# A change to a kernel

A Trainium2 kernel in raw Bass. Each change is traced through the code before it is run; then its result is given, and at the end why.

## The inputs

From the reference program:

~~~python
D_MODEL = 1024
BATCH = 1
SEQ = 256
DEPTH = 1
DEC_BATCH = 8
DEC_SEQ = 4
PAST_LEN = 2048
PAGE_SIZE = 128
HEAD_DIM = 64
ROPE_DIM = HEAD_DIM // 4
ROPE_THETA = 500000.0
SWA_Q_HEADS = 8
SWA_KV_HEADS = 2
SWA_WINDOW = 128
DIL_PAIRS = ((128, 1), (512, 4), (2048, 16))
DIL_KV_HEADS = 4
DIL_Q_HEADS = DIL_KV_HEADS * len(DIL_PAIRS)
DIL_MAX_WINDOW = 2048
MEM_TOKENS = 256
MEM_HEADS = 4
N_BRANCHES = 3
N_EXPERTS = 32
TOP_K = 4
D_FF = D_MODEL
SWIGLU_LIMIT = 7.0
SWIGLU_ALPHA = 1.702
BLOCK = 128
MOE_BLOCK = 128
RMS_EPS = 1e-5
IN_SPLITS = (SWA_Q_HEADS * HEAD_DIM, SWA_KV_HEADS * HEAD_DIM, SWA_KV_HEADS * HEAD_DIM,
             DIL_Q_HEADS * HEAD_DIM, DIL_KV_HEADS * HEAD_DIM, DIL_KV_HEADS * HEAD_DIM,
             MEM_HEADS * HEAD_DIM, N_BRANCHES * D_MODEL)
IN_WIDTH = sum(IN_SPLITS)
kernel_name = 'hybrid_swa_dilated_mem_moe_step'
_drawn_inputs = setup_inputs
def setup_inputs(seed: int = 0) -> dict:
    key = jax.random.key(seed)
    ks = jax.random.split(key, 26)
    f32 = jnp.float32
    def nrm(k, shape, scale):
        return jax.random.normal(k, shape, f32) * scale
    def gain(k, shape):
        return 1.0 + 0.05 * jax.random.normal(k, shape, f32)
    d = D_MODEL
    la = min(SWA_WINDOW, PAST_LEN)
    lb = min(DIL_MAX_WINDOW, PAST_LEN)
    kva = (DEPTH, DEC_BATCH, la, SWA_KV_HEADS, HEAD_DIM)
    kvb = (DEPTH, DEC_BATCH, lb, DIL_KV_HEADS, HEAD_DIM)
    kvm = (DEPTH, DEC_BATCH, MEM_TOKENS, MEM_HEADS, HEAD_DIM)
    wa = SWA_Q_HEADS * HEAD_DIM
    wb = DIL_KV_HEADS * HEAD_DIM
    wc = MEM_HEADS * HEAD_DIM
    return {
        'x_prompt': nrm(ks[0], (BATCH, SEQ, d), 1.0),
        'x_sample': nrm(ks[1], (DEC_BATCH, DEC_SEQ, d), 1.0),
        'cache_swa_k': nrm(ks[2], kva, 1.0),
        'cache_swa_v': nrm(ks[3], kva, 1.0),
        'cache_dil_k': nrm(ks[4], kvb, 1.0),
        'cache_dil_v': nrm(ks[5], kvb, 1.0),
        'cache_mem_k': nrm(ks[6], kvm, 1.0),
        'cache_mem_v': nrm(ks[7], kvm, 1.0),
        'mem_prompt': nrm(ks[8], (BATCH, MEM_TOKENS, d), 1.0),
        'norm_attn': gain(ks[9], (DEPTH, d)),
        'norm_mem': gain(ks[10], (DEPTH, d)),
        'w_in': nrm(ks[11], (DEPTH, d, IN_WIDTH), d ** -0.5),
        'w_mem_kv': nrm(ks[12], (DEPTH, d, 2 * wc), d ** -0.5),
        'sinks': nrm(ks[13], (DEPTH, SWA_Q_HEADS), 0.5),
        'w_br_a': nrm(ks[14], (DEPTH, wa, d), wa ** -0.5),
        'w_br_b': nrm(ks[15], (DEPTH, wb, d), wb ** -0.5),
        'w_br_c': nrm(ks[16], (DEPTH, wc, d), wc ** -0.5),
        'w_out': nrm(ks[17], (DEPTH, d, d), d ** -0.5),
        'norm_ffn': gain(ks[18], (DEPTH, d)),
        'w_router': nrm(ks[19], (DEPTH, d, N_EXPERTS), d ** -0.5),
        'b_router': nrm(ks[20], (DEPTH, N_EXPERTS), 0.01),
        'w_gate_up': nrm(ks[21], (DEPTH, N_EXPERTS, d, 2 * D_FF), d ** -0.5),
        'b_gate_up': nrm(ks[22], (DEPTH, N_EXPERTS, 2 * D_FF), 0.01),
        'w_down': nrm(ks[23], (DEPTH, N_EXPERTS, D_FF, d), D_FF ** -0.5),
        'b_down': nrm(ks[24], (DEPTH, N_EXPERTS, d), 0.01),
        'norm_final': gain(ks[25], (d,)),
    }
def setup_inputs(seed=0):
    import zlib
    import numpy as np
    out = dict(_drawn_inputs(seed))
    spreads = {}
    factors = {'sinks': 8.0, 'b_gate_up': 8.0, 'b_down': 8.0}
    for name, (base, spread) in spreads.items():
        noise = np.random.default_rng([zlib.crc32(name.encode()), seed]).standard_normal(out[name].shape)
        drawn = base * np.exp(spread * noise) if base else spread * noise
        out[name] = jnp.asarray(drawn.astype(out[name].dtype))
    for name, factor in factors.items():
        out[name] = (out[name] * factor).astype(out[name].dtype)
    return out
~~~

## The kernel

This version passes the check below. Parts that the changes do not touch are left out, as marked.

~~~python
from contextlib import ExitStack
import numpy as np
import concourse.bass as bass
from concourse import mybir
F32 = mybir.dt.float32
BF16 = mybir.dt.bfloat16
I32 = mybir.dt.int32
U32 = mybir.dt.uint32
ALU = mybir.AluOpType
ACT = mybir.ActivationFunctionType
AX = mybir.AxisListType
P = 128
D = 1024
KC = D // P
SEQ = 256
NB_S, NQ_S = 8, 4
NS = NB_S * NQ_S
PAST = 2048
HD = 64
NTOK = [P, P, NS]
ORDER = (2, 0, 1)
TOK0 = [0, P, 2 * P]
TT = SEQ + NS
WIN_A = 128
GROUPS = ((128, 1), (512, 4), (2048, 16))
NE = 32
TOPK = 4
BT = 64
NOV = (TT * TOPK) // BT
NBLK = NE + NOV
NGRP = 6
# ... lines 32 to 41 left out
def constants():
    cols, at = [], {}
    def put(name, a):
        a = np.asarray(a, np.float32).reshape(P, -1)
        at[name] = (sum(c.shape[1] for c in cols), a.shape[1])
# ... lines 47 to 60 left out
    before = new_i <= i[:, None]
# ... lines 62 to 72 left out
    half = HD // 8
    inv = np.float32(500000.0) ** (-np.arange(half, dtype=np.float32) / np.float32(half))
# ... lines 75 to 102 left out
def build(nc, d):
    es = ExitStack()
    with es:
# ... lines 106 to 117 left out
        cring = sb("cring", 2 * 2432)
# ... lines 119 to 122 left out
        pT = sb("pT", 2 * 512)
        stat = sb("stat", 256)
        params = sb("params", NPARAM)
        def const(name, n=P):
            a, w = CONST_AT[name]
            return cst[0:n, a:a + w]
        ident = const("ident")
# ... lines 130 to 148 left out
        x_v = x_tok.rearrange("p (t n) -> p t n", n=D)
        h_v = h_tok.rearrange("p (t n) -> p t n", n=D)
# ... lines 151 to 158 left out
        pT_n = probs[0:NS, 11 * P:14 * P].rearrange("p (c q) -> p c q", q=P)
# ... lines 160 to 165 left out
        bias_raw = [pT[:, 512 * i:512 * (i + 1)] for i in (0, 1)]
        bias_gu = mkv_tok[:, 0:1024].bitcast(BF16)
# ... lines 168 to 174 stand in the diff
        g_min, g_sig, u_clip, act = [cring[:, 192 + 512 * n:704 + 512 * n] for n in range(4)]
# ... lines 176 to 182 stand in the diff
        sel_d = cring[:, 3944:4040]
        ps = es.enter_context(nc.psum_tensor("ps", [P, 8 * 512], F32))
        def bank(i, n=1):
            return ps[:, i * 512:(i + n) * 512]
        names = """x0_in x1_in x2_in mem_in id_in cst_in params_in tail_self wblk0_in wblk1_in kc0_in kc1_in
        out_dma copy_dma v_self zeros sumsq root rstd ssum_ready hn_v hn_done tr_done tr_evicted proj_done
        proj_evicted rope_done gate_done gate_evicted gates_ready
        scores_done stat_ready exp_done p_ready pt_done pt_evicted pv_done o_evicted
        qw_ready kt_done ktv_evicted kta_evicted s_scores_b s_scores_done s_stat s_exp s_p_ready s_pt_done s_pt_evicted s_ptv_evicted
        s_pv_done s_ob_ready s_tok_done s_toka_evicted s_tokb_evicted s_ot_done osel_ready ehot_ready bias_split kc2_in kc3_in s_o_evicted br_done merged wout_done x2_done xtr_done xtr_evicted rt_done rt_evicted rsum_done mask_ready rank_done
# ... lines 193 to 199 stand in the diff
        W_QKV, W_MEM, W_GATE, W_BR = range(5), 5, range(6, 12), (12, 13)
        wblk_dmas = [4 if i in W_BR else 1 for i in range(14)]
        def wblk_ready(eng, i):
            eng.wait_ge(S[f"wblk{i % 2}_in"], 16 * sum(wblk_dmas[i % 2:i + 1:2]))
        def wait_wblk_used(eng, i):
            if i <= W_MEM:
                eng.wait_ge(S["proj_done"], min(3 * i + 3, 17))
            elif i in W_GATE:
# ... lines 208 to 227 left out
        norm_st = stat[:, 180:204]
# ... lines 229 to 274 left out
        SC_A = SP[:, 1536:1536 + 2 * NSM_A].rearrange("p (v n) -> p v n", n=NSM_A)
        PR_B = s_probs[:, 0:NSM_B]
# ... lines 277 to 287 stand in the diff
        OP_BC = bank(0, 4)
        OP_A = bank(6)
        def area(a, *shape):
            n = int(np.prod(shape))
            v = rt[:, a:a + n]
            if len(shape) == 2:
                return v.rearrange("p (a b) -> p a b", b=shape[1])
            if len(shape) == 3:
                return v.rearrange("p (a b c) -> p a b c", b=shape[1], c=shape[2])
            return v
        r_lg = area(2816, 3, NE)
        r_loc = area(0, 3, NE)
# ... lines 300 to 302 left out
        r_gm = area(296, 3, NE)
# ... lines 304 to 309 left out
        r_ove = area(1512, NE)
        r_base = area(1544, NE)
        r_cmp = area(1576, NOV, NE)
        r_exp = area(2152, NOV)
        r_tab = area(2170, NOV + NGRP).bitcast(I32)
        r_grp = area(2200, 4)
        r_top = area(2240, 3, 8)
        r_cut = area(2264, 3, NE)
        lT = area(2432, 384)
# ... lines 319 to 324 stand in the diff
        def kt_bank(g):
# ... lines 326 to 328 left out
        def evict_kt(eng, b, gi, copy, done):
            g = 5 * b + gi
            eng.wait_ge(S["kt_done"], g + 1)
            pieces, at = kt_group(cslot[b % 2], gi)
            n = len(pieces) * P
            copy(kTs2[b % 2][:, at:at + n], kt_bank(g)[:, 0:n]).then_inc(S[done], 1)
        @block.sync
        def _(sp):
            sp.dma_start(x_v[:, 0, :], d["x_prompt"][0, 0:P, :]).then_inc(S["x0_in"], 16)
            sp.dma_start(x_v[:, 1, :], d["x_prompt"][0, P:SEQ, :]).then_inc(S["x1_in"], 16)
            sp.dma_start(x_v[0:NS, 2, :], d["x_sample"].rearrange("b i n -> (b i) n")).then_inc(S["x2_in"], 16)
            sp.dma_start(ident, d["consts"][:, 0:P]).then_inc(S["id_in"], 16)
# ... lines 341 to 395 left out
            def store_new_kv():
# ... lines 397 to 399 left out
                for x, (a, b) in (("k", (0, 128)), ("v", (384, 512))):
                    sp.dma_start(d[f"swa_{x}_p"][0, 0].rearrange("r h n -> r (h n)"), kv[:, 1, a:b]).then_inc(S["out_dma"], 16)
                    sp.dma_start(d[f"swa_{x}_s"][0].rearrange("b r h n -> b r (h n)")[:, LA - NQ_S:, :],
                                    kv[0:NS, 2, a:b]).then_inc(S["out_dma"], 16)
                    outs += 2
                for x, (a, b) in (("k", (128, 384)), ("v", (512, 768))):
                    sp.dma_start(d[f"dil_{x}_p"][0, 0].rearrange("(t p) h n -> p t (h n)", p=P), kv[:, 0:2, a:b]).then_inc(S["out_dma"], 16)
                    sp.dma_start(d[f"dil_{x}_s"][0].rearrange("b r h n -> b r (h n)")[:, LB - NQ_S:, :],
                                    kv[0:NS, 2, a:b]).then_inc(S["out_dma"], 16)
                    outs += 2
                for x, a in (("k", 0), ("v", 256)):
                    sp.dma_start(d[f"mem_{x}_p"][0, 0].rearrange("(t p) h n -> p t (h n)", p=P),
                                    mkv[:, :, a:a + 256]).then_inc(S["out_dma"], 16)
# ... lines 413 to 461 left out
            def load_dyn(k, e):
                if k < 4:
                    src = d["w_gate_up"][0][bass.ds(e, 1), 256 * k:256 * (k + 1), :].rearrange("o (p c) n -> (o p) (c n)", c=2)
                else:
                    src = d["w_down"][0][bass.ds(e, 1), 512 * (k - 4):512 * (k - 3), :] \
                        .rearrange("o (p c) n -> (o p) (c n)", c=4)
                return sp.dma_start(ring[:, 2 * k * SLOT:2 * (k + 1) * SLOT], src).then_inc(pair_in[k], 16)
            def load_gate_up(b):
                for k in range(4):
                    sp.wait_ge(S["gu_used"], 8 * (b - 1) + 2 * k + 2)
                    load_pair(k, b)
            def load_down(b):
                sp.wait_ge(S["d_used"], 3 * (b - 1) + 2)
                load_pair(4, b)
                sp.wait_ge(S["y_done"], b)
                load_pair(5, b)
            load_gate_up(1)
            for b in range(2, NE):
                load_gate_up(b)
# ... lines 481 to 492 stand in the diff
                            load_dyn(k, e)
                        sp.wait_ge(S["y_done"], b)
                        for k in range(4, 6):
                            load_dyn(k, e)
            y_p = d["y_p"][0].rearrange("(t p) n -> p t n", p=P)
            for t in range(2):
# ... lines 499 to 506 stand in the diff
            pool.memset(aux[:, 4864:7072], 0.0).then_inc(S["zeros"], 1)
            pool.wait_ge(S["wblk0_in"], 16)
            pool.dma_start(mem_tok, d["mem_prompt"][0].rearrange("(t p) n -> p t n", p=P)).then_inc(S["mem_in"], 16)
            def load_bias(c):
                src = d["b_gate_up"][0][:, 512 * c:512 * c + 512]
                for part in range(3):
                    pool.dma_start(bias_raw[c % 2][NE * part:NE * part + NE, :], src).then_inc(S[f"bias{c % 2}_in"], 16)
# ... lines 514 to 529 left out
            pool.wait_ge(S["out_dma"], KV_OUT)
# ... lines 531 to 536 left out
            pool.wait_ge(S["rt_done"], 3)
# ... lines 538 to 543 stand in the diff
                act_e.activation(junk, src, ACT.Square, accum_out=norm_st[0:n_rows, col:col + 1]).then_inc(S["sumsq"], 1)
            def load_sqrt_table():
                act_e.activation(norm_st[:, 7:8], norm_st[:, 6:7], ACT.Sqrt)
            def roots(a, b, n_sumsq):
                act_e.wait_ge(S["sumsq"], n_sumsq)
                act_e.activation(norm_st[:, 8 + a:8 + b], norm_st[:, a:b], ACT.Sqrt, bias=norm_st[:, 6:7]).then_inc(S["root"], 1)
            act_e.wait_ge(S["v_self"], 2)
            load_sqrt_table()
            for t in range(3):
                act_e.wait_ge(S[f"x{t}_in"], 16)
                sumsq_and_scale(x_v[0:NTOK[t], t, :], None, NTOK[t], t, h_v[0:NTOK[t], t, :])
                roots(t, t + 1, t + 1)
            def scale_rows(src, dst, rows, n):
                act_e.activation(dst, src, ACT.Copy, scale=norm_st[0:rows, 16 + n:17 + n]).then_inc(S["hn_done"], 1)
# ... lines 558 to 594 left out
            for t in range(2):
                act_e.wait_ge(S["proj_done"], 16 + t)
                act_e.activation(mkv[:, t, :], bank(3 + t), ACT.Copy).then_inc(S["proj_evicted"], 1)
            gate_n = [0]
            def evict_gate():
# ... lines 600 to 602 left out
                act_e.activation(gT[:, m, :], bank(gate_bank(m))[:, 0:TT], ACT.Copy).then_inc(S["gate_evicted"], 1)
            def exps(u):
# ... lines 605 to 608 left out
                if br == "b":
                    act_e.activation(pr.rearrange("p n k -> p (n k)"), pr.rearrange("p n k -> p (n k)"), ACT.Exp,
                                     bias=st(u, 0, 1), accum_out=st(u, 1, 1)).then_inc(S["exp_done"], 1)
                    return
                src = unit_psum(u) if br == "c" else pr
                for j in range(4):
                    ins = act_e.activation(pr[:, j, :], src[:, j, :], ACT.Exp, bias=st(u, 0)[:, j:j + 1],
                                           accum_out=st(u, 1)[:, j:j + 1])
# ... lines 617 to 625 left out
            def evict_pt(u):
# ... lines 627 to 630 left out
                act_e.activation(dst, src, ACT.Copy).then_inc(S["pt_evicted"], 1)
            def evict_o(u):
# ... lines 633 to 635 left out
                tok = slice(TOK0[t], TOK0[t] + P)
# ... lines 637 to 680 left out
            for v in range(2):
                act_e.activation(PR_A[:, v, :], PR_A[:, v, :], ACT.Exp, bias=s_st[:, 2 + v:3 + v],
                                 accum_out=s_st[:, 6 + v:7 + v])
            act_e.activation(s_st[:, 8:10], s_st[:, 8:10], ACT.Exp)
            act_e.activation(PR_C, SC_C, ACT.Exp, bias=s_st[:, 1:2], accum_out=s_st[:, 5:6]).then_inc(S["s_exp"], 1)
# ... lines 686 to 700 left out
            act_e.activation(o_tok[:, P:2 * P], bank(5)[:, 0:P], ACT.Copy).then_inc(S["s_tokb_evicted"], 1)
# ... lines 702 to 708 left out
            for i, t in enumerate(ORDER):
# ... lines 710 to 719 left out
                act_e.activation(lT[:, TOK0[t]:TOK0[t] + r], bank(6)[:, TOK0[t]:TOK0[t] + r], ACT.Copy) \
# ... lines 721 to 723 left out
            def evict_rows(b):
                act_e.wait_ge(S["gath_done"], b + 1)
                act_e.activation(xg_sb, bank(6), ACT.Copy).then_inc(S["xg_evicted"], 1)
            def gate_sigmoid(b):
                act_e.wait_ge(S["g_ready"], b + 1)
                act_e.activation(g_sig, g_min, ACT.Sigmoid, scale=ALPHA).then_inc(S["sig_ready"], 1)
            def evict_at(b):
# ... lines 731 to 740 stand in the diff
                    act_e.wait_ge(S["sc_done"], 3 * n)
                    act_e.activation(selT, bank(selt_bank(n))[:, 0:TT], ACT.Copy).then_inc(S["selt_evicted"], 1)
                else:
                    act_e.activation(gateT, bank(4)[0:NE, 0:TT], ACT.Copy).then_inc(S["selt_evicted"], 1)
            evict_rows(0)
# ... lines 746 to 781 stand in the diff
                pieces, _, _ = tr_groups[g]
                v = tr_view(g)
                for j, src in enumerate(pieces):
                    n = src.shape[0]
                    ins = pe.transpose(v[:, j, :], src, ident[0:n, 0:n])
                ins.then_inc(S["tr_done"], 1)
            def k_rows(t, k):
                return slice(0, P) if t < 2 else slice(NS * (k % 4), NS * (k % 4) + NS)
# ... lines 790 to 849 left out
            def scores(u):
# ... lines 851 to 853 left out
                tok = slice(TOK0[t], TOK0[t] + P)
# ... lines 855 to 928 left out
            for b in range(NB_S):
# ... lines 930 to 937 left out
                first, last = b == 0, b == NB_S - 1
# ... lines 939 to 1038 left out
            pe.transpose(bank(6)[:, 0:P], o_tok[:, 0:P], ident).then_inc(S["s_ot_done"], 1)
# ... lines 1040 to 1069 left out
            def router(i):
                tok = slice(TOK0[ORDER[i]], TOK0[ORDER[i]] + NTOK[ORDER[i]])
# ... lines 1072 to 1081 left out
            def rank(t, others, own):
                out = bank(1 if t == 1 else 0)[:, t * NE:(t + 1) * NE]
                for n, t2 in enumerate(others):
                    pe.matmul(out, const("ones"), r_mask[:, t2, :], start=(n == 0), stop=False)
                if own:
                    return pe.matmul(out, const("tri"), r_mask[:, t, :], start=(not others), stop=True)
# ... lines 1088 to 1124 left out
            rank(0, (2,), True).then_inc(S["rank_done"], 1)
# ... lines 1126 to 1145 left out
            def gather(b):
                pe.wait_ge(S["sel_ready"], b + 1)
                if not isinstance(b, int) or b >= 1:
                    pe.wait_ge(S["xg_evicted"], b)
                for t in range(3):
                    n = NTOK[t]
                    for h in range(2):
                        ins = pe.matmul(bank(6)[64 * h:64 * h + 64, :], sel[0:n, t, :],
                                        h_v[0:n, t, h * 512:(h + 1) * 512], start=(t == 0), stop=(t == 2),
                                        skip_group_check=True)
                ins.then_inc(S["gath_done"], 1)
            def x_transposes(b):
                pe.wait_ge(S["xg_evicted"], b + 1)
                if not isinstance(b, int) or b >= 1:
                    pe.wait_ge(S["xt_ready"], b)
                for q in range(4):
                    rows = xg_sb[:, 256 * (q // 2):256 * (q // 2) + 256].rearrange("p (f c) -> p c f", c=2)[:, q % 2, :]
                    ins = pe.transpose(bank(7)[:, q * P:(q + 1) * P], rows, ident)
                ins.then_inc(S["xt_done"], 1)
# ... lines 1165 to 1178 stand in the diff
                if t == 0:
                    pe.wait_ge(S["selt_evicted"], n + 1)
                    if first:
# ... lines 1182 to 1196 stand in the diff
                if not isinstance(b, int) or b >= 2:
                    pe.wait_ge(S["act_ready"], b - 1)
                for k in range(KC):
                    if k % 2 == 0:
                        pe.wait_ge(pair_in[k // 2], 16 * b + 16)
                    for u in range(2):
                        for h in range(2):
                            a = k * SLOT + u * D + h * 512
                            ins = pe.matmul(bank(gu0 + u)[64 * h:64 * h + 64, :],
# ... lines 1206 to 1216 stand in the diff
                                        bias_gu[0:96, u * D + h * 512:u * D + (h + 1) * 512], start=False, stop=True,
                                        skip_group_check=True)
                ins.then_inc(S["gu_done"], 1)
            def a_transposes(b):
                pe.wait_ge(S["act_ready"], b + 1)
                if not isinstance(b, int) or b >= 1:
                    pe.wait_ge(S["at_evicted"], b)
                for q in range(4):
                    ins = pe.transpose(bank(4)[:, q * P:(q + 1) * P],
                                       act.rearrange("p (f c) -> p c f", c=4)[:, q, :], ident)
                ins.then_inc(S["at_done"], 1)
# ... lines 1228 to 1234 stand in the diff
                        pe.wait_ge(pair_in[4 + j // 2], 16 * b + 16)
                    for kk in (2 * j, 2 * j + 1):
                        for h in range(2):
                            a = (8 + j) * SLOT + (kk % 2) * D + h * 512
                            ins = pe.matmul(bank(5)[64 * h:64 * h + 64, :],
                                            aTe[:, kk % 4, (kk // 4) * 64:(kk // 4) * 64 + 64],
                                            ring[:, a:a + 512], start=(kk == 0), stop=(kk == KC - 1), skip_group_check=True)
                    ins.then_inc(S["d_used" if j < 3 else "y_done"], 1)
            def expert_hot(b):
                return e_hot[:, b, :]
            x_transposes(0)
            pe.wait_ge(S["bias_split"], 20)
            pe.wait_ge(S["ehot_ready"], 1)
            gate_up(0, 0, expert_hot(0))
            gather(1)
            x_transposes(1)
            pe.wait_ge(S["nov_ready"], 1)
            pe.matmul(bank(5)[:, 0:NE], r_novT[0:NE, :], const("tri", NE)[:, 0:NE], start=True, stop=True)
            pe.matmul(bank(5)[:, NE:2 * NE], r_novT[0:NE, :], const("tri_incl", NE)[:, 0:NE],
# ... lines 1254 to 1263 stand in the diff
                    x_transposes(b + 1)
# ... lines 1265 to 1294 stand in the diff
            told = {}
            def signal(ins, name):
# ... lines 1297 to 1299 left out
            def link(ins):
                chain[0] += 1
                ins.then_inc(S["v_self"], 1)
                v.wait_ge(S["v_self"], chain[0])
            def inverse_roots(a, b, n_root):
                ss, tmp, inv = norm_st[:, a:b], norm_st[:, 8 + a:8 + b], norm_st[:, 16 + a:16 + b]
# ... lines 1306 to 1357 left out
            for t in range(3):
# ... lines 1359 to 1362 left out
                for src, nh in ((q_tok[0:r, t, 0:1280], 20), (kv[0:r, t, 0:384], 6)):
                    hv = src.rearrange("p (h n) -> p h n", n=HD)
                    x1, x2 = hv[:, :, 0:8], hv[:, :, 8:16]
# ... lines 1366 to 1397 left out
            def unit_norm(u):
# ... lines 1399 to 1411 left out
                v.tensor_tensor(pr, pr, st(u, 2).unsqueeze(2).to_broadcast([P, 4, nk]), ALU.mult).then_inc(S["p_ready"], 1)
# ... lines 1413 to 1476 left out
            def add_wout(i, n):
# ... lines 1478 to 1481 left out
                xs = x_v[0:r, t, n * 512:(n + 1) * 512]
# ... lines 1483 to 1496 left out
            def choose(i):
# ... lines 1498 to 1505 left out
                if t == 2:
                    link(v.tensor_tensor(mask, lg, cut, ALU.not_equal))
                    v.tensor_scalar(mask, mask, const("valid")[:, 2:3], None, ALU.mult).then_inc(S["mask_ready"], 1)
# ... lines 1509 to 1532 left out
            v.tensor_tensor(sel[:, 0::2, :], const("iota_slot").unsqueeze(1).to_broadcast([P, 2, BT]),
                            r_loc[:, 0::2, 0:1].to_broadcast([P, 2, BT]), ALU.is_equal).then_inc(S["sel0_ready"], 1)
# ... lines 1535 to 1540 left out
            v.tensor_tensor(sel[:, 1, :], const("iota_slot"), r_loc[:, 1, 0:1].to_broadcast([P, BT]), ALU.is_equal) \
                .then_inc(S["sel_ready"], 1)
            def select(b):
                if b >= 1:
                    v.wait_ge(S["gath_done"], b)
                v.tensor_tensor(sel, const("iota_slot").unsqueeze(1).to_broadcast([P, 3, BT]),
                                r_loc[:, :, b:b + 1].to_broadcast([P, 3, BT]), ALU.is_equal).then_inc(S["sel_ready"], 1)
# ... lines 1548 to 1587 left out
            v.tensor_tensor(r_gm, r_gap, r_sum.unsqueeze(2).to_broadcast([P, 3, NE]), ALU.mult).then_inc(S["selg_ready"], 1)
# ... lines 1589 to 1602 left out
            vt = ecols[:, 4:7]
            cmp_e = bsel[0]
            link(v.memset(bcnt, float(NE)))
            link(v.memset(brow, float(NE * BT)))
            link(v.tensor_scalar(r_ove, r_ove, float(NE), None, ALU.add))
            link(v.tensor_tensor(r_cmp[0:1], r_ove[0:1, :].unsqueeze(1).to_broadcast([1, NOV, NE]),
                                 const("iota_ov", 1).unsqueeze(2).to_broadcast([1, NOV, NE]), ALU.subtract))
            link(v.tensor_scalar(r_cmp[0:1], r_cmp[0:1], float(NE), None, ALU.is_le))
            link(v.tensor_reduce(r_exp[0:1, :], r_cmp[0:1], AX.X, ALU.add))
# ... lines 1612 to 1658 stand in the diff
                    ins.then_inc(S["v_self"], 1)
                    v.wait_ge(S["v_self"], (b - NE) * per_block + (base + seen[0]))
                v.wait_ge(S["gath_done"], b)
                own(v.tensor_scalar(sel_d, r_g1.rearrange("p t e -> p (t e)"), brow, 0.0, ALU.subtract, ALU.max))
                own(v.scalar_tensor_tensor(sel_d, sel_d, float(BT), sel_d, ALU.is_le, ALU.mult))
                own(v.tensor_reduce(vt, sel_d.rearrange("p (t e) -> p t e", e=NE), AX.X, ALU.add))
                v.tensor_tensor(sel, const("iota_slot").unsqueeze(1).to_broadcast([P, 3, BT]),
                                vt.unsqueeze(2).to_broadcast([P, 3, BT]), ALU.is_equal).then_inc(S["sel_ready"], 1)
# ... lines 1667 to 1673 stand in the diff
                own(v.scalar_tensor_tensor(ecur2, bcnt, float(NE), bcnt, ALU.is_lt, ALU.mult))
                own(v.tensor_tensor(ecur, ecur, ecur2, ALU.add))
                own(v.tensor_scalar(bcnt, bcnt, 1.0, None, ALU.add))
                v.wait_ge(S["y_done"], b)
                v.tensor_scalar(sel_b[:, :], const("kmod", 96), ecur[0:96, :], None, ALU.is_equal) \
# ... lines 1679 to 1707 stand in the diff
_OUTS = [('y_p', (1, SEQ, D)), ('y_s', (NB_S, NQ_S, D)),
# ... lines 1709 to 1729 left out
    for name, shape in _OUTS:
# ... lines 1731 to 1734 left out
~~~

## The check

Each version is built for the chip and then run in the instruction-level simulator with its race detector on. The run must end, and the outputs must be finite and agree with the reference within bounds. A version can fail by a data race, a semaphore race, a deadlock, NaN or inf, wrong values, a read of memory that it has not written, or a refusal by the build. The simulator fills memory that was never written with NaN and refuses most reads of bytes that still belong to an earlier tile.

## Change 1, to the kernel above

~~~diff
--- before.py
+++ after.py
@@ -168,7 +168,7 @@
         b_dn = hT[0:NE, 0:D]
         gateT = hT[0:NE, D:D + TT]
         selT = cring[:, 4552:4552 + TT]
-        selg = pT[:, 0:3 * P].rearrange("p (t h s) -> p t h s", t=3, h=2)
+        selg = pT[:, 0:3 * P].rearrange("p (t s) -> p t s", t=3)
         e_hot = probs[0:96, 0:1024].bitcast(BF16).rearrange("p (e s) -> p e s", s=BT)
         rt = qT
         sel = cring[:, 0:192].rearrange("p (t s) -> p t s", s=BT)
@@ -176,7 +176,9 @@
         xTe = cring[:, 2240:2752].rearrange("p (q m) -> p q m", m=P)
         xg_sb = cring[:, 4040:4552]
         aTe = cring[:, 2752:3264].rearrange("p (q m) -> p q m", m=P)
-        y_sb = cring[:, 3264:3776]
+        y2 = [cring[:, 3264:3776], pT[:, 384:896]]
+        x2 = x_v[0:64, 2, 0:512]
+        g_final2 = x_v[0:64, 2, 512:1024]
         sel_b = cring[0:96, 3776:3808].bitcast(BF16)
         bsel = [cring[:, 3808 + 32 * n:3840 + 32 * n] for n in range(4)]
         ecols = cring[:, 3936:3944]
@@ -193,7 +195,7 @@
         sel0_ready cnt_done nov_ready ov_done ov_evicted gaps_ready gap_exp tables bdn_in bias0_in bias1_in wo0_in wo1_in
         sel_ready gath_done xg_evicted xt_done xt_ready gu_done g_ready sig_ready act_ready at_done at_evicted
         y_done y_evicted gu_used d_used selb_ready
-        gain_in selg_ready selt_done selt_evicted sc_done sc_added fin_done""".split()
+        gain_in selg_ready selt_done selt_evicted sc_done sc_added fin_done x2_split g2_in x2_sums""".split()
         S = {n: sem(n) for n in names}
         pair_in = [sem(f"pair{k}_in") for k in range(6)]
         block = es.enter_context(nc.Block())
@@ -277,11 +279,11 @@
         PR_C = s_probs[:, NSM_B:NSM_B + LM]
         PR_A = s_probs[:, NSM_B + LM:NSM_B + LM + 2 * NSM_A].rearrange("p (v n) -> p v n", n=NSM_A)
         def sc_bank(n, t):
-            if isinstance(n, int) and n < NE - 1:
+            if isinstance(n, int) and n < NPAIR:
                 return (6, 4, 6)[t]
             return (0, 2, 6)[t]
         def selt_bank(n):
-            return 6 if isinstance(n, int) and n == NE - 1 else 4
+            return 6 if isinstance(n, int) and n == NPAIR else 4
         def pt_chunk(c):
             return (pT_s[:, c, :].rearrange("p (u h x) -> p h u x", u=4, h=4),
                     bank(4 + c // 4 % 2)[:, P * (c % 4):P * (c % 4 + 1)].rearrange("p (h u x) -> p h u x", h=4, u=4))
@@ -319,6 +321,7 @@
         r_cnt = area(2214, 4)
         g_final = area(2400, D)
         KV_OUT = 16 * 10
+        NPAIR = NE // 2
         COUNT_AT = 8
         GATES_FIRST = 4
         GATES_IN_VALUES = (1, 3, 5)
@@ -481,12 +484,12 @@
                 load_down(b - 1)
                 if b == COUNT_AT:
                     sp.wait_ge(S["tables"], 1)
-                    n_blk = sp.value_load(r_tab[0:1, NOV:NOV + 1], min_val=NE, max_val=NBLK)
+                    n_pair = sp.value_load(r_tab[0:1, NOV:NOV + 1], min_val=NPAIR, max_val=NBLK // 2)
             load_down(NE - 1)
-            with sp.Fori(NE, NBLK, NGRP) as g:
-                with sp.If(g < n_blk):
+            with sp.Fori(NPAIR, NBLK // 2, NGRP // 2) as g:
+                with sp.If(g < n_pair):
                     for j in range(NGRP):
-                        b = g + j
+                        b = 2 * g + j
                         e = sp.value_load(r_tab[0:1, bass.ds(b - NE, 1)], min_val=0, max_val=NE - 1)
                         sp.wait_ge(S["gu_used"], 8 * b)
                         for k in range(4):
@@ -499,8 +502,10 @@
                 sp.wait_ge(S["fin_done"], t + 1)
                 sp.dma_start(y_p[:, t, :], x_v[:, t, :]).then_inc(S["out_dma"], 16)
             sp.wait_ge(S["fin_done"], 3)
-            sp.dma_start(d["y_s"].rearrange("b i n -> (b i) n"), x_v[0:NS, 2, :]).then_inc(S["out_dma"], 16)
-            sp.wait_ge(S["out_dma"], KV_OUT + 48)
+            for h in range(2):
+                sp.dma_start(d["y_s"].rearrange("b i n -> (b i) n")[:, 512 * h:512 * h + 512], x2[NS * h:NS * h + NS, :]) \
+                    .then_inc(S["out_dma"], 16)
+            sp.wait_ge(S["out_dma"], KV_OUT + 64)
             sp.wait_ge(S["copy_dma"], 16 * (2 * NB_S + 2))
         @block.gpsimd
         def _(pool):
@@ -538,6 +543,11 @@
             pool.dma_start(b_dn, d["b_down"][0]).then_inc(S["bdn_in"], 16)
             pool.wait_ge(S["tables"], 1)
             pool.dma_start(g_final, d["norm_final"].unsqueeze(0).to_broadcast([P, D])).then_inc(S["gain_in"], 16)
+            pool.wait_ge(S["x2_split"], 1)
+            for h in range(2):
+                pool.dma_start(g_final2[NS * h:NS * h + NS, :],
+                               d["norm_final"].unsqueeze(0)[:, 512 * h:512 * h + 512].to_broadcast([NS, 512])) \
+                    .then_inc(S["g2_in"], 16)
         @block.scalar
         def _(act_e):
             def sumsq_and_scale(src, dst, n_rows, col, junk):
@@ -731,10 +741,13 @@
                 act_e.wait_ge(S["at_done"], b + 1)
                 act_e.activation(aTe, bank(4)[:, :].rearrange("p (q m) -> p q m", m=P), ACT.Copy) \
                     .then_inc(S["at_evicted"], 1)
-            def evict_y(b):
+            def evict_y(b, pair, odd):
                 act_e.wait_ge(S["y_done"], b + 1)
-                act_e.wait_ge(S["sc_done"], 3 * b + 3)
-                act_e.activation(y_sb, bank(5), ACT.Copy).then_inc(S["y_evicted"], 1)
+                if odd == 0:
+                    act_e.wait_ge(S["sc_done"], 3 * pair + 3)
+                for h in range(2):
+                    act_e.activation(y2[h][64 * odd:64 * odd + 64, :], bank(5)[64 * h:64 * h + 64, :], ACT.Copy) \
+                        .then_inc(S["y_evicted"], 1)
             def evict_selt(n):
                 act_e.wait_ge(S["selt_done"], n + 1)
                 if not isinstance(n, int) or n >= 1:
@@ -746,36 +759,43 @@
             act_e.wait_ge(S["gaps_ready"], 1)
             act_e.activation(r_gap, r_gap, ACT.Exp).then_inc(S["gap_exp"], 1)
             evict_rows(1)
+            act_e.activation(x2[NS:2 * NS, :], x_v[0:NS, 2, 512:1024], ACT.Copy).then_inc(S["x2_split"], 1)
             for b in range(1, NE):
                 gate_sigmoid(b - 1)
-                evict_selt(b - 1)
+                if b % 2 == 1:
+                    evict_selt(b // 2)
                 evict_at(b - 1)
                 if b + 1 < NE:
                     evict_rows(b + 1)
                 else:
                     gate_sigmoid(b)
-                evict_y(b - 1)
+                evict_y(b - 1, (b - 1) // 2, (b - 1) % 2)
                 if b == COUNT_AT:
                     act_e.wait_ge(S["tables"], 1)
-                    n_blk = act_e.value_load(r_tab[0:1, NOV:NOV + 1], min_val=NE, max_val=NBLK)
+                    n_pair = act_e.value_load(r_tab[0:1, NOV:NOV + 1], min_val=NPAIR, max_val=NBLK // 2)
             evict_at(NE - 1)
-            evict_selt(NE - 1)
-            evict_selt(NE)
-            evict_y(NE - 1)
-            with act_e.Fori(NE, NBLK, NGRP) as g:
-                with act_e.If(g < n_blk):
+            evict_selt(NPAIR)
+            evict_y(NE - 1, NPAIR - 1, 1)
+            with act_e.Fori(NPAIR, NBLK // 2, NGRP // 2) as g:
+                with act_e.If(g < n_pair):
                     for j in range(NGRP):
-                        b = g + j
+                        b, pair = 2 * g + j, g + j // 2
                         evict_rows(b)
                         gate_sigmoid(b)
                         evict_at(b)
-                        evict_y(b)
-                        evict_selt(b + 1)
+                        evict_y(b, pair, j % 2)
+                        if j % 2 == 1:
+                            evict_selt(pair + 1)
             load_sqrt_table()
             for t in range(3):
-                act_e.wait_ge(S["sc_added"], 3 * n_blk + (t + 1))
-                sumsq_and_scale(x_v[0:NTOK[t], t, :], None, NTOK[t], t, h_v[0:NTOK[t], t, :])
-                roots(t, t + 1, 9 + t)
+                act_e.wait_ge(S["sc_added"], 3 * n_pair + (t + 1))
+                if t < 2:
+                    sumsq_and_scale(x_v[:, t, :], None, P, t, h_v[:, t, :])
+                    roots(t, t + 1, 9 + t)
+                else:
+                    act_e.activation(h_v[0:64, 2, 0:512], x2, ACT.Square, accum_out=norm_st[0:64, 3:4]).then_inc(S["sumsq"], 1)
+                    act_e.wait_ge(S["x2_sums"], 1)
+                    roots(t, t + 1, 9 + t)
         @block.tensor
         def _(pe):
             def transposes(g):
@@ -1165,14 +1185,13 @@
             def sel_transposes(n):
                 pe.wait_ge(S["selg_ready"], n + 1)
                 if not isinstance(n, int) or n >= 1:
-                    pe.wait_ge(S["sc_added"], 3 * n - 1 if selt_bank(n) == 4 else 3 * n)
+                    pe.wait_ge(S["sc_added"], 3 * n)
                 for t in range(3):
                     r, tok = NTOK[t], slice(TOK0[t], TOK0[t] + NTOK[t])
                     if isinstance(n, int) and n == 0:
                         ins = pe.transpose(bank(4)[0:NE, tok], r_gm[0:r, t, :], ident[0:r, 0:r])
                     else:
-                        ins = pe.transpose(bank(selt_bank(n))[:, tok], selg[0:r, t, :, :].rearrange("p h s -> p (h s)"),
-                                           ident[0:r, 0:r])
+                        ins = pe.transpose(bank(selt_bank(n))[:, tok], selg[0:r, t, :], ident[0:r, 0:r])
                 ins.then_inc(S["selt_done"], 1)
             def scatter(n, t):
                 first = isinstance(n, int) and n == 0
@@ -1182,15 +1201,18 @@
                         pe.wait_ge(S["bdn_in"], 16)
                         pe.wait_ge(S["ov_evicted"], 1)
                     else:
-                        pe.wait_ge(S["y_evicted"], n)
+                        pe.wait_ge(S["y_evicted"], 4 * n - 1)
                         pe.wait_ge(S["sc_added"], 3 * n)
                 elif t == 2 and sc_bank(n, 2) == sc_bank(n, 0):
                     pe.wait_ge(S["sc_added"], 3 * n + 1)
                 r, tok = NTOK[t], slice(TOK0[t], TOK0[t] + NTOK[t])
                 for h in range(2):
-                    half = slice(64 * h, 64 * h + 64)
-                    ins = pe.matmul(bank(sc_bank(n, t) + h)[0:r, :], gateT[:, tok] if first else selT[half, tok],
-                                    b_dn[:, 512 * h:512 * h + 512] if first else y_sb[half, :], start=True, stop=True)
+                    if t == 0 and h == 1 and not first:
+                        pe.wait_ge(S["y_evicted"], 4 * n)
+                    out = bank(sc_bank(n, t) + h)[0:r, :] if t < 2 else bank(sc_bank(n, t))[NS * h:NS * h + NS, :]
+                    ins = pe.matmul(out, gateT[:, tok] if first else selT[:, tok],
+                                    b_dn[:, 512 * h:512 * h + 512] if first else y2[h], start=True, stop=True,
+                                    skip_group_check=True)
                 ins.then_inc(S["sc_done"], 1)
             def gate_up(b, gu0, one_hot):
                 pe.wait_ge(S["xt_ready"], b + 1)
@@ -1206,11 +1228,11 @@
                                             xTe[:, k % 4, (k // 4) * 64:(k // 4) * 64 + 64], ring[:, a:a + 512],
                                             start=(k == 0), stop=False, skip_group_check=True)
                     ins.then_inc(S["gu_used"], 1)
-                    if isinstance(b, int) and b >= 1:
+                    if isinstance(b, int) and b % 2 == 1:
                         if k == 0:
-                            sel_transposes(b - 1)
+                            sel_transposes(b // 2)
                         elif k in (2, 4, 6):
-                            scatter(b - 1, k // 2 - 1)
+                            scatter(b // 2, k // 2 - 1)
                 for u in range(2):
                     for h in range(2):
                         ins = pe.matmul(bank(gu0 + u)[64 * h:64 * h + 64, :], one_hot,
@@ -1228,7 +1250,7 @@
             def down(b, j0, j1):
                 if j0 == 0:
                     if not isinstance(b, int) or b >= 1:
-                        pe.wait_ge(S["y_evicted"], b)
+                        pe.wait_ge(S["y_evicted"], 2 * b)
                     pe.wait_ge(S["at_evicted"], b + 1)
                 for j in range(j0, j1):
                     if j % 2 == 0:
@@ -1254,10 +1276,12 @@
                       start=True, stop=True).then_inc(S["ov_done"], 1)
             for b in range(1, NE):
                 gate_up(b, 2 * (b % 2), expert_hot(b))
-                pe.wait_ge(S["sc_added"], 3 * b - 1)
+                if b % 2 == 1:
+                    pe.wait_ge(S["sc_added"], 3 * (b // 2) + 2)
                 a_transposes(b - 1)
                 if b + 1 < NE:
-                    pe.wait_ge(S["sc_added"], 3 * b)
+                    if b % 2 == 1:
+                        pe.wait_ge(S["sc_added"], 3 * (b // 2) + 3)
                     gather(b + 1)
                 down(b - 1, 0, 2)
                 if b + 1 < NE:
@@ -1265,30 +1289,28 @@
                 down(b - 1, 2, 4)
                 if b == COUNT_AT:
                     pe.wait_ge(S["tables"], 1)
-                    n_blk = pe.value_load(r_tab[0:1, NOV:NOV + 1], min_val=NE, max_val=NBLK)
+                    n_pair = pe.value_load(r_tab[0:1, NOV:NOV + 1], min_val=NPAIR, max_val=NBLK // 2)
             a_transposes(NE - 1)
-            sel_transposes(NE - 1)
+            down(NE - 1, 0, 2)
+            sel_transposes(NPAIR)
+            down(NE - 1, 2, 4)
             for t in range(3):
-                down(NE - 1, t, t + 1)
-                scatter(NE - 1, t)
-            sel_transposes(NE)
-            down(NE - 1, 3, 4)
-            for t in range(3):
-                scatter(NE, t)
-            with pe.Fori(NE, NBLK, NGRP) as g:
-                with pe.If(g < n_blk):
+                scatter(NPAIR, t)
+            with pe.Fori(NPAIR, NBLK // 2, NGRP // 2) as g:
+                with pe.If(g < n_pair):
                     for j in range(NGRP):
-                        b = g + j
-                        pe.wait_ge(S["sc_added"], 3 * b + 3)
+                        b, pair = 2 * g + j, g + j // 2
+                        pe.wait_ge(S["sc_added"], 3 * pair + 3)
                         gather(b)
                         x_transposes(b)
                         pe.wait_ge(S["selb_ready"], b - (NE - 1))
                         gate_up(b, 0, sel_b[:, :])
                         a_transposes(b)
                         down(b, 0, 4)
-                        sel_transposes(b + 1)
-                        for t in range(3):
-                            scatter(b + 1, t)
+                        if j % 2 == 1:
+                            sel_transposes(pair + 1)
+                            for t in range(3):
+                                scatter(pair + 1, t)
         @block.vector
         def _(v):
             chain = [0]
@@ -1612,47 +1634,50 @@
             link(v.tensor_scalar(r_exp[0:1, :], r_exp[0:1, :], float(NE - 1), None, ALU.min))
             link(v.tensor_copy(r_tab[0:1, 0:NOV], r_exp[0:1, :]))
             for j in range(NOV // NGRP):
-                ins = v.tensor_scalar(r_grp[0:1, j:j + 1], r_ove[0:1, NE - 1:NE], float(NE + NGRP * j), float(NGRP),
+                ins = v.tensor_scalar(r_grp[0:1, j:j + 1], r_ove[0:1, NE - 1:NE], float(NE + NGRP * j), float(NGRP // 2),
                                       ALU.is_gt, ALU.mult)
             link(ins)
             link(v.tensor_reduce(r_grp[0:1, 3:4], r_grp[0:1, 0:3], AX.X, ALU.add))
-            link(v.tensor_scalar(r_grp[0:1, 3:4], r_grp[0:1, 3:4], float(NE), None, ALU.add))
+            link(v.tensor_scalar(r_grp[0:1, 3:4], r_grp[0:1, 3:4], float(NPAIR), None, ALU.add))
             signal(v.tensor_copy(r_tab[0:1, NOV:NOV + 1], r_grp[0:1, 3:4]), "tables")
-            def gate_select(n, rank, gate):
-                v.wait_ge(S["selt_done"], n)
+            def gate_select(pair, odd, rank, gate):
+                if odd == 0:
+                    v.wait_ge(S["selt_done"], pair + 1)
                 for t in range(3):
-                    ins = v.scalar_tensor_tensor(selg[:, t], const("iota_slot").unsqueeze(1).to_broadcast([P, 2, BT]),
-                                                 rank(t), gate(t).unsqueeze(2).to_broadcast([P, 2, BT]),
-                                                 ALU.is_equal, ALU.mult)
-                ins.then_inc(S["selg_ready"], 1)
+                    ins = v.scalar_tensor_tensor(selg[:, t, BT * odd:BT * odd + BT], const("iota_slot"), rank(t),
+                                                 gate(t).to_broadcast([P, BT]), ALU.is_equal, ALU.mult)
+                if odd == 1:
+                    ins.then_inc(S["selg_ready"], 1)
             def gate_select_block(b):
                 if b == 0:
                     v.wait_ge(S["selg_ready"], 1)
-                gate_select(b + 1, lambda t: r_loc[:, t, b:b + 1], lambda t: r_gm[:, t, b:b + 1])
+                gate_select(b // 2, b % 2, lambda t: r_loc[:, t, b:b + 1], lambda t: r_gm[:, t, b:b + 1])
             def add_rows(n):
                 for t in range(3):
-                    r, at = NTOK[t], sc_bank(n, t)
                     v.wait_ge(S["sc_done"], 3 * n + (t + 1))
                     if not isinstance(n, int) or n >= 1:
                         v.wait_ge(S["sc_added"], 3 * n - (2 - t))
-                    v.tensor_tensor(x_v[0:r, t, :], x_v[0:r, t, :], bank(at, 2)[0:r, :], ALU.add).then_inc(S["sc_added"], 1)
+                    elif t == 2:
+                        v.wait_ge(S["x2_split"], 1)
+                    xs, rows = (x_v[:, t, :], bank(sc_bank(n, t), 2)) if t < 2 else (x2, bank(sc_bank(n, t))[0:64, :])
+                    v.tensor_tensor(xs, xs, rows, ALU.add).then_inc(S["sc_added"], 1)
             for b in range(1, NE):
                 activate(b - 1, 2 * ((b - 1) % 2), link)
-                add_rows(b - 1)
+                if b % 2 == 1:
+                    add_rows(b // 2)
                 gate_select_block(b - 1)
                 if b + 1 < NE:
                     select(b + 1)
                     evict_x(b + 1)
                 if b == COUNT_AT:
-                    n_blk = v.value_load(r_tab[0:1, NOV:NOV + 1], min_val=NE, max_val=NBLK)
+                    n_pair = v.value_load(r_tab[0:1, NOV:NOV + 1], min_val=NPAIR, max_val=NBLK // 2)
             activate(NE - 1, 2 * ((NE - 1) % 2), link)
             gate_select_block(NE - 1)
-            add_rows(NE - 1)
-            add_rows(NE)
+            add_rows(NPAIR)
             base = chain[0]
             per_block = 4 + 5 + 2 + 2
             vg = bsel[1][:, 0:3]
-            def v_overflow(b):
+            def v_overflow(b, pair, odd):
                 seen = [0]
                 def own(ins):
                     seen[0] += 1
@@ -1667,7 +1692,7 @@
                 sel_e = sel_d.rearrange("p (t e) -> p t e", e=NE)
                 own(v.scalar_tensor_tensor(r_cut, sel_e, 0.0, r_gm, ALU.is_gt, ALU.mult))
                 own(v.tensor_reduce(vg, r_cut, AX.X, ALU.add))
-                gate_select(b + 1, lambda t: vt[:, t:t + 1], lambda t: vg[:, t:t + 1])
+                gate_select(pair, odd, lambda t: vt[:, t:t + 1], lambda t: vg[:, t:t + 1])
                 own(v.tensor_scalar(brow, brow, float(BT), None, ALU.add))
                 own(v.tensor_scalar(cmp_e, r_ove, bcnt, None, ALU.is_le))
                 own(v.tensor_reduce(ecur, cmp_e, AX.X, ALU.add))
@@ -1679,29 +1704,36 @@
                     .then_inc(S["selb_ready"], 1)
                 evict_x(b)
                 activate(b, 0, own)
-                add_rows(b + 1)
+                if odd == 1:
+                    add_rows(pair + 1)
                 assert seen[0] == per_block, seen
-            with v.Fori(NE, NBLK, NGRP) as g:
-                with v.If(g < n_blk):
+            with v.Fori(NPAIR, NBLK // 2, NGRP // 2) as g:
+                with v.If(g < n_pair):
                     for j in range(NGRP):
-                        v_overflow(g + j)
+                        v_overflow(2 * g + j, g + j // 2, j % 2)
             tail = [0]
             def tail_link(ins):
                 tail[0] += 1
                 ins.then_inc(S["tail_self"], 1)
                 v.wait_ge(S["tail_self"], tail[0])
             v.wait_ge(S["gain_in"], 16)
+            v.wait_ge(S["g2_in"], 32)
             for t in range(3):
-                r = NTOK[t]
                 ss, tmp, inv = norm_st[:, t:t + 1], norm_st[:, 8 + t:9 + t], norm_st[:, 16 + t:17 + t]
+                if t == 1:
+                    part, swap = norm_st[0:64, 3:4], norm_st[0:64, 4:5]
+                    v.wait_ge(S["sumsq"], 11)
+                    tail_link(v.tensor_copy(swap[0:NS, :], part[NS:2 * NS, :]))
+                    tail_link(v.tensor_copy(swap[NS:2 * NS, :], part[0:NS, :]))
+                    v.tensor_tensor(norm_st[0:64, 2:3], part, swap, ALU.add).then_inc(S["x2_sums"], 1)
                 v.wait_ge(S["root"], 8 + t)
                 tail_link(v.reciprocal(inv, tmp))
                 tail_link(v.scalar_tensor_tensor(tmp, ss, D * EPS, inv, ALU.add, ALU.mult))
                 tail_link(v.tensor_tensor(tmp, tmp, inv, ALU.mult))
                 tail_link(v.tensor_scalar(tmp, tmp, -0.5 * D ** 0.5, 1.5 * D ** 0.5, ALU.mult, ALU.add))
                 tail_link(v.tensor_tensor(inv, inv, tmp, ALU.mult))
-                v.scalar_tensor_tensor(x_v[0:r, t, :], x_v[0:r, t, :], inv[0:r, :], g_final[0:r, :],
-                                       ALU.mult, ALU.mult).then_inc(S["fin_done"], 1)
+                xs, gs = (x_v[:, t, :], g_final) if t < 2 else (x2, g_final2)
+                v.scalar_tensor_tensor(xs, xs, inv[0:xs.shape[0], :], gs, ALU.mult, ALU.mult).then_inc(S["fin_done"], 1)
 _INS = ['x_prompt', 'x_sample', 'cache_swa_k', 'cache_swa_v', 'cache_dil_k', 'cache_dil_v', 'cache_mem_k',
         'cache_mem_v', 'mem_prompt', 'w_in', 'w_mem_kv', 'w_br_a', 'w_br_b', 'w_br_c', 'w_out',
         'w_gate_up', 'b_gate_up', 'w_down', 'b_down', 'norm_final']
~~~

### Trace

1. Hunks in order.
- Layout: `selg` becomes [P, 3, 128] in `pT[:, 0:384]`. `y_sb` becomes `y2` (`cring[:, 3264:3776]` and `pT[:, 384:896]`). `x2` and `g_final2` are new views of rows 0:64 of token tile 2.
- Semaphores `x2_split`, `g2_in` and `x2_sums` are added.
- `sc_bank`, `selt_bank` and `NPAIR` = 16 now count pairs.
- SP: pair loop bounds; two `y_s` stores; final `out_dma` count.
- Pool: two loads of `g_final2`.
- ACT: `evict_y`, `evict_selt` cadence, the split copy, the tail for tile 2.
- PE: `sel_transposes`, `scatter`, `gate_up`, `down`, both block loops.
- DVE: `r_grp`, `gate_select`, `add_rows`, loops, tail.

2. Loop bounds. NOV = 288*4/64 = 18 and NBLK = 50, so `Fori(NPAIR, NBLK // 2, NGRP // 2)` runs g = 16, 19, 22. `b = 2 * g + j` gives 32..37, 38..43, 44..49. `r_grp` contributes 3 for each group reached, plus 16, so `n_pair` is 16, 19, 22 or 25. Every group holds whole pairs, and the four engines that branch load the same word. The bounds agree.

3. Does the pair layout agree end to end? `selg[:, t, BT * odd:BT * odd + BT]` puts block parity in the upper or lower 64 columns, so after transposition row 64*odd+slot of `selT` is that slot. `evict_y` copies `bank(5)[64 * h:64 * h + 64, :]` (column half h) into `y2[h][64 * odd:64 * odd + 64, :]`. Both operands have K = 128 rows indexed the same way. Copies such as partitions 64 to 0 keep 64 lanes with starts at 64 and 0. The product is the sum over both blocks.

4. Semaphore values for the first pair. Scatter 0 is the bias term. `selg_ready` is 1 from the gates, and pair 0 raises it to 2 at block 1. PE at b=3 runs `sel_transposes(1)`, which waits for 2; DVE reaches that in its b=2 trip. `selt_done` becomes 2, and `gate_select(1, 0, ...)` waits for `pair + 1` = 2 before overwriting `selg`. `scatter(1, 0)` waits for `y_evicted` 3, then 4 before h = 1; each block gives 2, and ACT does block 1 in its b=2 trip. `evict_y(2, 1, 0)` waits for `sc_done` 6, which PE gives inside `gate_up(3)`. ACT does `evict_selt(1)` before it. No cycle appears.

5. Middle and last trips. b=31 gives n = 15 (blocks 28, 29), needing `y_evicted` 60. After the loop, `sel_transposes(16)` needs `selg_ready` 17, from block 31, and `sc_added` 48. `scatter(16)` needs `y_evicted` 63 and 64 = 2*32. ACT issues `evict_at(31)`, `evict_selt(16)`, `evict_y(31, 15, 1)`. PE issues `down(31, 0, 2)`, the transposes, `down(31, 2, 4)`, the scatters. These orders meet.

6. PSUM banks at odd b. Banks 6 and 7 take t=0: `gate_up` has waited for `xt_ready` b+1, so gathered rows and their transposes were evicted. Banks 4 and 5 take t=1: `selt_evicted` frees 4, and `y_evicted` 4n frees 5. The weaker 4n-1 wait covers only the h=0 write to bank 6 (or 0), which ACT is not reading; the h=1 write waits for 4n. t=2 in bank 6 waits for `sc_added` 3n+1. `a_transposes` then waits for `3 * (b // 2) + 2` before bank 4, and `down` follows it on bank 5. `gather` waits for `3 * (b // 2) + 3`.

7. Do even b lose a needed wait? No scatter happens there. `gather(b + 1)` still waits for `xg_evicted` b+1, `x_transposes` for `xt_ready`, `a_transposes` for `at_evicted`, and `down` for `y_evicted` 2(b-1). The removed waits guarded scatters that no longer exist.

8. `scatter(16)` uses banks 0-3 and 6. Banks 0, 1 held block 30 and banks 2, 3 held block 31; `a_transposes(31)` waited for `act_ready` 32, covering both. Bank 6 held selT 16, evicted before t=0.

9. Overflow, pair 16. j=0: `sc_added` 51 equals 3*17. `gate_up(32)` writes banks 0, 1, whose adds are in that count. j=1: `gate_up(33)` rewrites banks 0, 1 while its own `act_ready` wait is only for b-1; `a_transposes(32)` before it on PE waited for 33. `scatter(17)` needs 67 and 68 = 2*34. `evict_selt(17)` needs `sc_done` 51. `add_rows(17)` runs at odd only. DVE's next block needs `gath_done` and `y_done`, both supplied by PE without a missing scatter. `per_block` stays 13, as `gate_select` never calls `own`.

10. Tile 2 in 64 rows. For t=2 the output is `bank(...)[NS * h:NS * h + NS, :]`, starts 0 and 32, separate quadrants. The Trainium skill's PSUM page clears bits per bank and quadrant, so the second `start=True` leaves the first half alone. `add_rows` reads rows 0:64, all written.

11. Who fills `x2` rows 32:64? ACT copies `x_v[0:NS, 2, 512:1024]` there and increments `x2_split`; DVE waits for it at n=0, t=2. Pool overwrites columns 512:1024 only after the same semaphore, so the source has been read. ACT's copy follows `gaps_ready`, late in DVE's routing work, so earlier uses of x lie behind it. The out-projection lines are left out.

12. Could `pT[:, 384:896]` still hold biases? Both `bias_raw` halves overlap it. The first write waits for `y_done` 1, which lies behind PE's `bias_split` 20; the splitting lines are left out, but PE needs the whole split there. `selg` ends at 384, so it does not meet `y2[1]`.

13. Tail. `sc_added` finishes at 3*n_pair+3, matching t=2. The ACT Square of `x2` writes `norm_st[0:64, 3:4]` and makes `sumsq` 11. DVE at t=1 waits for 11; ACT needs nothing from DVE before that but the `sc_added` counts, which DVE raises ahead of its tail. The two copies exchange rows 0:32 and 32:64, each with `tail_link`, and the sum goes to column 2, raising `x2_sums`. ACT's root then raises `root` to 10, which DVE awaits at t=2, ordering its own read of column 2 as well. The VectorE page's warning on same-engine read-after-write is met by these waits.

14. Final multiply and stores. `g_final2` rows 0:32 hold gains 0:512 and rows 32:64 hold 512:1024, matching `x2`; DVE waits for `g2_in` 32, the full count of two DMAs. Both SBUF inputs start at partition 0. Stores are two `y_p` and two `y_s`: 4*16 = 64.

15. Weighing: no count, bank or layout fault was found. The riskiest new access is `y2[1]` over the bias staging, closed by `pe.wait_ge(S["bias_split"], 20)` ahead of the first `y_done`; next is Pool's overwrite of the old x columns, closed by `pool.wait_ge(S["x2_split"], 1)`. What remains is risk in omitted lines that alias `pT` or tile 2. The forecast is a pass.

Verdict before the run: it passes the check (chance of passing: 82 in 100).

### Result

The version was refused by the build.

~~~text
AssertionError: tensor_tensor partition size mismatch: AP[0] has 32 partitions, AP[2] has 64 partitions
  line 1764, in kernel: build(nc, d)
  line 1314, in build: @block.vector
  line 1667, in _: add_rows(b // 2)
  line 1663, in add_rows: v.tensor_tensor(xs, xs, rows, ALU.add).then_inc(S["sc_added"], 1)
~~~

## Trying a fix

The message comes from `add_rows(b // 2)` at b=1: the output has 32 partitions and the third operand, AP[2], has 64. The bank slice `[0:64, :]` accounts for 64, and `x2 = x_v[0:64, 2, 0:512]` should match it. But the vector function already binds `x1, x2 = hv[:, :, 0:8], hv[:, :, 8:16]`, so `x2` is its local throughout. `add_rows` is nested there and sees the last rope view, from t=2 with r=32, not the outer view. The change's choice of name set this off. The tail's `(x2, g_final2)` has the same slip. The 64-row view needs a name that no engine function rebinds. Renaming rope's views would reach left-out lines, so the view is renamed at its definition and every use.

~~~diff
--- before.py
+++ after.py
@@ -178,5 +178,5 @@
         aTe = cring[:, 2752:3264].rearrange("p (q m) -> p q m", m=P)
         y2 = [cring[:, 3264:3776], pT[:, 384:896]]
-        x2 = x_v[0:64, 2, 0:512]
+        x2_rows = x_v[0:64, 2, 0:512]
         g_final2 = x_v[0:64, 2, 512:1024]
         sel_b = cring[0:96, 3776:3808].bitcast(BF16)
@@ -504,5 +504,5 @@
             sp.wait_ge(S["fin_done"], 3)
             for h in range(2):
-                sp.dma_start(d["y_s"].rearrange("b i n -> (b i) n")[:, 512 * h:512 * h + 512], x2[NS * h:NS * h + NS, :]) \
+                sp.dma_start(d["y_s"].rearrange("b i n -> (b i) n")[:, 512 * h:512 * h + 512], x2_rows[NS * h:NS * h + NS, :]) \
                     .then_inc(S["out_dma"], 16)
             sp.wait_ge(S["out_dma"], KV_OUT + 64)
@@ -760,5 +760,5 @@
             act_e.activation(r_gap, r_gap, ACT.Exp).then_inc(S["gap_exp"], 1)
             evict_rows(1)
-            act_e.activation(x2[NS:2 * NS, :], x_v[0:NS, 2, 512:1024], ACT.Copy).then_inc(S["x2_split"], 1)
+            act_e.activation(x2_rows[NS:2 * NS, :], x_v[0:NS, 2, 512:1024], ACT.Copy).then_inc(S["x2_split"], 1)
             for b in range(1, NE):
                 gate_sigmoid(b - 1)
@@ -794,5 +794,5 @@
                     roots(t, t + 1, 9 + t)
                 else:
-                    act_e.activation(h_v[0:64, 2, 0:512], x2, ACT.Square, accum_out=norm_st[0:64, 3:4]).then_inc(S["sumsq"], 1)
+                    act_e.activation(h_v[0:64, 2, 0:512], x2_rows, ACT.Square, accum_out=norm_st[0:64, 3:4]).then_inc(S["sumsq"], 1)
                     act_e.wait_ge(S["x2_sums"], 1)
                     roots(t, t + 1, 9 + t)
@@ -1660,5 +1660,5 @@
                     elif t == 2:
                         v.wait_ge(S["x2_split"], 1)
-                    xs, rows = (x_v[:, t, :], bank(sc_bank(n, t), 2)) if t < 2 else (x2, bank(sc_bank(n, t))[0:64, :])
+                    xs, rows = (x_v[:, t, :], bank(sc_bank(n, t), 2)) if t < 2 else (x2_rows, bank(sc_bank(n, t))[0:64, :])
                     v.tensor_tensor(xs, xs, rows, ALU.add).then_inc(S["sc_added"], 1)
             for b in range(1, NE):
@@ -1733,5 +1733,5 @@
                 tail_link(v.tensor_scalar(tmp, tmp, -0.5 * D ** 0.5, 1.5 * D ** 0.5, ALU.mult, ALU.add))
                 tail_link(v.tensor_tensor(inv, inv, tmp, ALU.mult))
-                xs, gs = (x_v[:, t, :], g_final) if t < 2 else (x2, g_final2)
+                xs, gs = (x_v[:, t, :], g_final) if t < 2 else (x2_rows, g_final2)
                 v.scalar_tensor_tensor(xs, xs, inv[0:xs.shape[0], :], gs, ALU.mult, ALU.mult).then_inc(S["fin_done"], 1)
 _INS = ['x_prompt', 'x_sample', 'cache_swa_k', 'cache_swa_v', 'cache_dil_k', 'cache_dil_v', 'cache_mem_k',
~~~

Both DVE uses now take the 64-row view, matching the bank rows and `g_final2`, while rope keeps its locals. The rename adds no instruction, count or memory. The refusal stopped the build before any run, so a second fault could still show: an omitted alias of rows 32:64 of tile 2 or of `pT`, or an ordering fault in the tail. The printed waits and pair counts agree, so a pass is likely. Chance of passing: 85 in 100.

The patched version passed the check.

The run confirms that the build accepts the renamed view and that every check then passes; the patched version was not run on a chip. The patch cures the fault for the check, adds no wait, and gives up no part of the change. The SP and ACT renames were not tested apart, and no printed line there rebinds the old name. That renaming rope's views "would reach left-out lines" is a guess at lines not printed. The try's `r=32` also rests on a left-out line, where `r` is set; the 32 partitions in the message agree with it, as does `NTOK[2]`.

## Why change 1 failed

Python's scoping decides the case: a name assigned anywhere in a function's body, and not declared `nonlocal` or `global` there, is local to all of that body. Functions nested in it that do not bind the name themselves resolve it there before the enclosing `build`. That rule belongs to the language, not to the chip; the demand for equal partition counts comes from the message.

Before the change, `build` had no view of this name on any printed line, and `add_rows` sliced `x_v[0:r, t, :]` directly, so the rotary loop's temporary could hide nothing.

On a chip. The build refuses this version, so no program exists and nothing reaches a chip.

The trace in hindsight. Step 10 went wrong. It checked only the PSUM operand ("`add_rows` reads rows 0:64, all written") and took `x2` in `add_rows` to be the layout view. Step 11 asked who fills the rows of `x2`, but not which object the name denotes in each engine's function.

Step 14's final multiply, with gains "matching `x2`", is false for the same reason, while its waits and store count stand. At t = 2, `xs` in `v.scalar_tensor_tensor(xs, xs, inv[0:xs.shape[0], :], gs, ...)` would also have been the rotary slice, a slice of `kv` rather than of tile 2. Step 15's forecast of a pass falls with them, and so does "What remains is risk in omitted lines": the line that rebinds `x2` is printed.

The ACT and SP uses resolve as the trace assumed as far as the printed lines show, since none of them rebinds the name there. The counts in steps 2 to 9 stand on recount, and the patched version passed without touching them. The trace named no second fault, and the run showed none.

To carry over. When a change adds a name to an enclosing build function and reads it in nested engine functions, search each of those functions for an assignment to the same name, loop unpackings included, before checking the operand's shape.
